# A change to a kernel

A Trainium2 kernel in raw Bass for eight cores. Each change is traced through the code before it is run; then its result is given, and at the end why.

## The inputs

From the reference program:

~~~python
D_MODEL = 1024
BATCH = 8
SEQ = 2048
DEPTH = 2
DEC_BATCH = 128
DEC_SEQ = 1
PAST_LEN = 8192
N_A_LAYERS = DEPTH // 2
N_B_LAYERS = DEPTH - N_A_LAYERS
CHUNK = 128
A_WIDTH = 2 * D_MODEL
A_GROUPS = 8
A_GROUP_DIM = A_WIDTH // A_GROUPS
HEAD_DIM = 64
N_HEADS = D_MODEL // HEAD_DIM
N_KV_HEADS = 4
GQA_GROUP = N_HEADS // N_KV_HEADS
WINDOW = 128
Q_BLOCK = 128
ROT_DIM = HEAD_DIM // 4
ROPE_THETA = 500000.0
EPS = 1e-5
BUF_LEN = min(WINDOW, PAST_LEN)
def setup_inputs(seed: int = 0) -> dict:
    key = jax.random.key(seed)
    ks = jax.random.split(key, 20)
    f32 = jnp.float32
    nrm = lambda k, shape, scale: jax.random.normal(k, shape, f32) * scale
    return {
        'x_prompt': nrm(ks[0], (BATCH, SEQ, D_MODEL), 1.0),
        'x_sample': nrm(ks[1], (DEC_BATCH, DEC_SEQ, D_MODEL), 1.0),
        'cache_k': nrm(ks[2], (DEC_BATCH, BUF_LEN, N_KV_HEADS, HEAD_DIM), 1.0),
        'cache_v': nrm(ks[3], (DEC_BATCH, BUF_LEN, N_KV_HEADS, HEAD_DIM), 1.0),
        'norm_a': 1.0 + nrm(ks[4], (N_A_LAYERS, D_MODEL), 0.1),
        'w_in_a': nrm(ks[5], (N_A_LAYERS, D_MODEL, 3 * A_WIDTH), D_MODEL ** -0.5),
        'v_norm_a': 1.0 + nrm(ks[6], (N_A_LAYERS, A_WIDTH), 0.1),
        'w_s_a': nrm(ks[7], (N_A_LAYERS, A_GROUPS, CHUNK, CHUNK), CHUNK ** -0.5),
        'b_s_a': 1.0 + nrm(ks[8], (N_A_LAYERS, A_GROUPS, CHUNK), 0.1),
        'w_out_a': nrm(ks[9], (N_A_LAYERS, A_WIDTH, D_MODEL), A_WIDTH ** -0.5),
        'kv_norm': 1.0 + nrm(ks[10], (D_MODEL,), 0.1),
        'w_kv': nrm(ks[11], (D_MODEL, 2 * N_KV_HEADS * HEAD_DIM), D_MODEL ** -0.5),
        'norm_b': 1.0 + nrm(ks[12], (N_B_LAYERS, D_MODEL), 0.1),
        'w_in_b': nrm(ks[13], (N_B_LAYERS, D_MODEL, 2 * N_HEADS * HEAD_DIM), D_MODEL ** -0.5),
        'sinks_b': nrm(ks[14], (N_B_LAYERS, N_HEADS), 1.0),
        'w_out_b': nrm(ks[15], (N_B_LAYERS, N_HEADS * HEAD_DIM, D_MODEL), (N_HEADS * HEAD_DIM) ** -0.5),
        'final_norm': 1.0 + nrm(ks[16], (D_MODEL,), 0.1),
    }
~~~

## The kernel

This version passes the check below. Parts that the changes do not touch are left out, as marked.

~~~python
import contextlib
import numpy as np
import concourse.bass as bass
import concourse.mybir as mybir
from concourse.bass_utils import run_bass_kernel_spmd
F32 = mybir.dt.float32
BF16 = mybir.dt.bfloat16
AF = mybir.ActivationFunctionType
ALU = mybir.AluOpType
AX = mybir.AxisListType
NCORES = 8
D = 1024
SEQ = 2048
NT = SEQ // 128
NS = 16
AW = 2048
EPS = 1e-5
NEG = -1.0e30
LN2 = 0.6931471805599453
class Region:
    def __init__(self, lo, hi):
        self.lo = lo
        self.hi = hi
    def take(self, n):
        at = self.lo
        self.lo += -(-n // 32) * 32
        assert self.lo <= self.hi, (self.lo, self.hi)
        return at
    def split(self, n):
        at = self.take(n)
        return Region(at, at + n)
class Count:
    def __init__(self, sem):
        self.sem = sem
        self.n = 0
    def up(self, ins):
        ins.then_inc(self.sem, 1)
        self.n += 1
        return self.n
def n_x(blk, c):
    return c + 1 if blk == 0 else 5 + (blk - 1) * 4 + c + 1
def n_v(blk, cb, c):
    return cb * 5 + c + 1 if blk == 0 else 20 + (blk - 1) * 16 + cb * 4 + c + 1
n_h = n_x
def u_hn(blk, c):
    return 2 * blk + c // 2 + 1 + (1 if blk > 0 and c % 2 == 0 else 0)
def n_cc(blk, cc):
    return blk * 16 + cc + 1
def n_z(blk, cc):
    return cc + 1 if blk == 0 else 17 + (blk - 1) * 16 + cc + 1
def n_o(blk, c, db):
    return 2 * c + db + 1 if blk == 0 else 10 + (blk - 1) * 8 + 2 * c + db + 1
def n_b(t):
    return 1 if t == 0 else 2 if t == NT else t + 2
def n_th(t, j):
    return 2 * (n_b(t) - 1) + j + 1
def y_n(t):
    return t + 1
SAMPLE_AT = {1: "tS", 2: "kS0", 3: "kS1", 4: "kS2", 5: "kS3", 6: "sS", 7: "pT", 8: "pm", 9: "oS", 10: "out0", 11: "out1"}
def build_program():
    nc = bass.Bass("TRN2", target_bir_lowering=False)
    V, S, G, P, SP = nc.vector, nc.scalar, nc.gpsimd, nc.tensor, nc.sync
    def din(name, shape):
        return nc.dram_tensor(name, list(shape), F32, kind="ExternalInput").ap()
    def dout(name, shape):
        return nc.dram_tensor(name, list(shape), F32, kind="ExternalOutput").ap()
# ... lines 67 to 97 left out
    nav = dout("nav", [NS, AW])
    h1s = nc.dram_tensor("h1s", [SEQ + 128, D], F32).ap()
    hns = nc.dram_tensor("hns", [SEQ + 128, D], BF16).ap()
    es = contextlib.ExitStack()
    with es:
        base = -(-nc.sbuf_base // 64) * 64
        top = nc.sbuf_top - 64
        es.enter_context(nc.sbuf_tensor("arena", [128, (nc.sbuf_top - base) // 128 * 32], F32))
        def sem(name):
            return es.enter_context(nc.semaphore(name))
        def sb(name, shape, dt, rg):
            n = 4 if dt == F32 else 2
            for s in shape[1:]:
                n *= s
            return nc.alloc_sbuf_tensor_at("sb_" + name, list(shape), dt, offset=rg.take(n))
        rg = Region(base, top)
        rc = rg.split(1408)
        WA = [None] * 12
# ... lines 116 to 119 left out
        bk = [es.enter_context(nc.psum_tensor(f"ps_bk{i}", [128, 512], F32)) for i in range(8)]
        bkT = [b[:].bitcast(BF16).rearrange("p (k t) -> p k t", k=8) for b in bk]
        identb = sb("identb", [128, 128], BF16, rc)
# ... lines 123 to 130 left out
        ssvs = sb("ssvs", [128, 4], F32, rc)
        sv4 = sb("sv4", [128, 4], F32, rc)
        rsv4 = sb("rsv4", [128, 4], F32, rc)
        ssv1 = sb("ssv1", [128, 1], F32, rc)
        tmv = sb("tmv", [128, 1], F32, rc)
        rsv = sb("rsv", [128, 1], F32, rc)
# ... lines 137 to 139 left out
        mhalf = sb("mhalf", [128, 4], F32, rc)
        hTsm = sb("hTsm", [128, 8, NS], BF16, rc)
        ra = Region(rg.lo, top)
        WO = [sb(f"WO{i}", [128, 16, 512], BF16, ra) for i in range(2)]
        wsTm = sb("wsTm", [128, 8, 128], BF16, ra)
        cmask = sb("cmask", [128, 128], BF16, ra)
        btile = sb("btile", [128, 8, 128], BF16, ra)
        bs0 = sb("bs0", [128, 8], F32, ra)
        w00 = sb("w00", [128, 8], F32, ra)
# ... lines 149 to 155 left out
        wsss = sb("wsss", [128, 8, NS], BF16, ra)
# ... lines 157 to 167 left out
        gvrow = wo1f[:, 0:AW]
        vf32 = wo1f[:, AW:2 * AW]
        WB = [WA[4], WA[5], WA[6], WA[7], WA[0]]
        WOB = [WA[8], WA[1]]
# ... lines 172 to 236 left out
        sSb = pD[:, 0:258].rearrange("p (a k) -> p a k", a=2)
        d_ident, d_ga, d_xss, d_gvrow, d_nav = (sem(n) for n in ("d_ident", "d_ga", "d_xss", "d_gvrow", "d_nav"))
        d_small = sem("d_small")
        d_xs = [sem(f"d_xs{i}") for i in range(2)]
        d_x0 = [sem(f"d_x0{i}") for i in range(4)]
        d_wa = [sem(f"d_wa{i}") for i in range(12)]
        d_wo = [sem(f"d_wo{i}") for i in range(2)]
        d_mix = sem("d_mix")
        d_hs = [sem(f"d_hs{i}") for i in range(2)]
        d_h1 = [sem(f"d_h1_{i}") for i in range(2)]
        d_h1s = sem("d_h1s")
        d_hn = [sem(f"d_hn{i}") for i in range(2)]
        d_hTS = sem("d_hTS")
# ... lines 250 to 257 left out
        pe_x, pe_v, pe_g, pe_u, pe_gs, pe_z, pe_o = (sem("pe_" + n) for n in ("x", "v", "g", "u", "gs", "z", "o"))
        act_sq, act_xn = sem("act_sq"), sem("act_xn")
        act_vsq, act_silu, act_vf = sem("act_vsq"), sem("act_silu"), sem("act_vf")
        pool_xm, pool_xr, pool_rv = sem("pool_xm"), sem("pool_xr"), sem("pool_rv")
        dve_xT, dve_v, dve_sv, dve_svm, dve_wss, dve_cm = (
            sem("dve_" + n) for n in ("xT", "v", "sv", "svm", "wss", "cm"))
        dve_y1, dve_zz, dve_h, dve_smp, dve_yTs, dve_nav = (sem("dve_" + n) for n in ("y1", "zz", "h", "smp", "yTs", "nav"))
# ... lines 265 to 279 left out
        w_in_v = w_in_a.rearrange("(k p) c -> p k c", p=128)
        w_out_v = w_out_a.rearrange("(k p) c -> p k c", p=128)
# ... lines 282 to 284 left out
        def sp_program():
            SP.dma_start(out=x0[0][:], in_=xp[0:128, :]).then_inc(d_x0[0], 16)
            SP.dma_start(out=gaT[:], in_=gaT_d[:, :]).then_inc(d_ga, 16)
            SP.dma_start(out=x0[1][:], in_=xp[128:256, :]).then_inc(d_x0[1], 16)
            SP.dma_start(out=x0[2], in_=xp[256:384, :]).then_inc(d_x0[2], 16)
            SP.dma_start(out=x0[3], in_=xp[384:512, :]).then_inc(d_x0[3], 16)
            SP.dma_start(out=hsA[0][0:NS, :], in_=xsm[:, :]).then_inc(d_xss, 16)
            SP.dma_start(out=gvrow[0:NS, :], in_=gv_row.partition_broadcast(NS)).then_inc(d_gvrow, 16)
            SP.dma_start(out=gvT[:], in_=gvT_d[:, :]).then_inc(d_small, 16)
            SP.dma_start(out=bs0[:], in_=bs0_d.partition_broadcast(128)).then_inc(d_small, 16)
            SP.dma_start(out=w00[:], in_=w00_d.partition_broadcast(128)).then_inc(d_small, 16)
            SP.dma_start(out=gkvT[:], in_=gkvT_d[:, :]).then_inc(d_small, 16)
            SP.dma_start(out=gbT[:], in_=gbT_d[:, :]).then_inc(d_small, 16)
            def store_hn(blk, c):
                r0 = SEQ if c == 4 else (blk * 4 + c) * 128
                n = NS if c == 4 else 128
                SP.wait_ge(act_hn, n_h(blk, c))
                SP.dma_start(out=hns[r0:r0 + n, :], in_=hn[c % 2][0:n, :]).then_inc(d_hn[c % 2], 16)
            for blk in range(4):
                if blk > 0:
                    store_hn(blk - 1, 2)
                    store_hn(blk - 1, 3)
                if blk == 0:
                    SP.wait_ge(dve_nav, 1)
                    SP.dma_start(out=nav[:, :], in_=vf32[0:NS, :]).then_inc(d_nav, 16)
                if blk < 3:
                    for c in range(2):
                        r0 = ((blk + 1) * 4 + c) * 128
                        SP.wait_ge(act_xn, n_x(blk, 2 + c))
                        SP.dma_start(out=xs[c][:], in_=xp[r0:r0 + 128, :]).then_inc(d_xs[c], 16)
                for c in range(2):
                    r0 = (blk * 4 + c) * 128
                    if blk == 0:
                        SP.wait_ge(pe_z, n_z(0, 16))
                        SP.wait_ge(act_xn, n_x(0, 4))
                    else:
                        SP.wait_ge(d_h1[c], nth(2 * blk))
# ... lines 322 to 342 left out
            def load_hT(t):
                if t >= 3:
                    SP.wait_ge(pe_b[4], n_b(t - 3))
                SP.dma_start_transpose(out=hTb[t % 3][:], in_=hns[t * 128:(t + 1) * 128, :]).then_inc(d_hTb[t % 3], 16)
                if t >= 3:
                    SP.wait_ge(pool_rot, n_b(t - 3))
                SP.dma_start(out=rope[t % 3][:], in_=rope_d[t * 128:(t + 1) * 128, :]).then_inc(d_rope[t % 3], 16)
            def load_h1(t):
                if t >= 4:
                    SP.wait_ge(act_yn, y_n(t - 4))
                SP.dma_start(out=hsB[t % 4][:], in_=h1s[t * 128:(t + 1) * 128, :]).then_inc(d_hsB[t % 4], 16)
            def store_y(t):
                SP.wait_ge(pool_out, y_n(t))
                SP.dma_start(out=yp[t * 128:(t + 1) * 128, :], in_=yn[t % 2][:]).then_inc(d_y[t % 2], 16)
# ... lines 357 to 376 left out
            for t in range(NT + 2):
# ... lines 378 to 397 left out
                if t == 14:
                    SP.wait_ge(pool_yS, 1)
                    SP.dma_start(out=ysm[:, :], in_=hsS[0:NS, :]).then_inc(d_ys, 16)
            SP.wait_ge(d_nav, 16)
            SP.wait_ge(d_nkp, 32)
            SP.wait_ge(d_cpy, nth(2 * NS))
# ... lines 404 to 407 left out
        def pe_program():
            def x_T(blk, c):
                n = NS if c == 4 else 128
                P.wait_ge(act_xn, n_x(blk, c))
                if n_x(blk, c) == 1:
                    P.wait_ge(d_ident, 16)
                else:
                    P.wait_ge(dve_xT, n_x(blk, c) - 1)
                src = xsn[c % 2]
                for k in range(8):
                    ins = P.transpose(bkT[6][:, k, 0:n], src[0:n, k * 128:(k + 1) * 128], identb[0:n, 0:n])
                ins.then_inc(pe_x, 1)
            def v_part(blk, cb, c):
# ... lines 421 to 423 left out
                if blk == 0 and c == 0:
                    P.wait_ge(d_wa[4 + cb], 16)
                if blk > 0 and cb == 0:
                    P.wait_ge(dve_h, n_o(blk - 1, 2 + c // 2, c % 2))
                    if blk == 1 and c < 2:
                        P.wait_ge(dve_h, n_o(0, 4, c))
                if i > 4:
                    P.wait_ge(dve_v, i - 4)
                n = NS if c == 4 else 128
                pt = bk[(i - 1) % 4]
                for k in range(8):
                    lhs = xTs[:, k, :] if c == 4 else xT[:, k, c * 128:(c + 1) * 128]
                    ins = P.matmul(pt[0:n, :], lhs, WA[4 + cb][:, k, :], start=(k == 0), stop=(k == 7))
                ins.then_inc(pe_v, 1)
            def gate_up(blk, cc):
                co = (cc % 4) * 128
                wu, wg = WA[cc // 4], WA[8 + cc // 4]
                pg, pu = bk[cc % 2], bk[2 + cc % 2]
                if blk == 0 and cc % 4 == 0:
                    P.wait_ge(d_wa[8 + cc // 4], 16)
                if cc < 2:
                    P.wait_ge(dve_v, n_v(blk, 3, 4 if blk == 0 else 3))
                else:
                    P.wait_ge(act_silu, n_cc(blk, cc - 2) + (1 if blk else 0))
                for k in range(8):
                    ins = P.matmul(pg[:], wg[:, k, co:co + 128], xT[:, k, :], start=(k == 0), stop=(k == 7))
                ins.then_inc(pe_g, 1)
                if blk == 0 and cc % 4 == 0:
                    P.wait_ge(d_wa[cc // 4], 16)
                if cc >= 2:
                    P.wait_ge(dve_y1, n_cc(blk, cc - 2))
                for k in range(8):
                    ins = P.matmul(pu[:], wu[:, k, co:co + 128], xT[:, k, :], start=(k == 0), stop=(k == 7))
                ins.then_inc(pe_u, 1)
                if blk == 0:
                    for o, w in ((0, wg), (16 * NS, wu)):
# ... lines 460 to 463 left out
            def mix(blk, cc):
                pz = bk[4 + cc % 2]
                if cc == 0:
                    P.wait_ge(dve_wss, blk + 1)
                if cc >= 2:
                    P.wait_ge(dve_zz, n_cc(blk, cc - 2))
                for c in range(4):
                    ins = P.matmul(pz[:, c * 128:(c + 1) * 128], vraw[c][:, cc * 128:(cc + 1) * 128], wss[c][:, cc // 2, :],
                                   start=True, stop=True)
                ins.then_inc(pe_z, 1)
            def out_part(blk, c, db):
                i = n_o(blk, c, db)
                n = NS if c == 4 else 128
                pt = bk[(2 * c + db) % 4]
                if c < 2:
                    if 2 * c + db < 2:
                        P.wait_ge(act_silu, n_cc(blk, 15) + (1 if blk else 0))
                    else:
                        P.wait_ge(dve_y1, n_cc(blk, 15))
                else:
                    P.wait_ge(dve_h, i - 4)
                if blk == 0 and c == 0:
                    P.wait_ge(d_wo[db], 16)
                if c == 4 and db == 0:
                    P.wait_ge(dve_yTs, 1)
                for cc in range(16):
                    if c == 0 and db == 0:
                        P.wait_ge(pool_y, n_cc(blk, cc))
                    lhs = yTs[:, cc, :] if c == 4 else yT[:, cc, c * 128:(c + 1) * 128]
                    ins = P.matmul(pt[0:n, :], lhs, WO[db][:, cc, :], start=(cc == 0), stop=(cc == 15))
                ins.then_inc(pe_o, 1)
            for blk in range(4):
# ... lines 496 to 513 left out
                if blk == 0:
                    P.wait_ge(dve_smp, 2)
                    P.wait_ge(dve_zz, n_cc(0, 14))
                    for cc in range(16):
                        ins = P.matmul(bk[4][:, cc * NS:(cc + 1) * NS], vraws[0:NS, cc * 128:(cc + 1) * 128],
                                       wsss[0:NS, cc // 2, :], start=True, stop=True)
                    ins.then_inc(pe_z, 1)
                for c in range(4):
                    out_part(blk, c, 0)
                    if blk < 3 and c != 1:
                        x_T(blk + 1, c)
                    out_part(blk, c, 1)
                    if blk < 3 and c == 0:
                        x_T(blk + 1, 1)
# ... lines 528 to 578 left out
            def k_T(t):
                P.wait_ge(pool_rot, n_b(t))
                P.wait_ge(act_kx, n_b(t))
                P.wait_ge(act_b2, n_b(t))
                for p in range(2):
                    ins = P.transpose(bkT[7][:, p, :], qk[t % 2][:, 16 + 2 * p:18 + 2 * p, :].rearrange("p h d -> p (h d)"), identb[:])
                ins.then_inc(pe_kT, 1)
            def q_T(t):
                P.wait_ge(pool_rot, n_b(t))
                P.wait_ge(act_b2, n_b(t))
                P.wait_ge(act_b1, n_b(t))
                P.wait_ge(dve_sg, n_th(NT if t == 0 else t, 0))
                for m in range(8):
                    ins = P.transpose(bkT[4][:, m, :], qk[t % 2][:, 2 * m:2 * m + 2, :].rearrange("p h d -> p (h d)"), identb[:])
                ins.then_inc(pe_qT, 1)
# ... lines 594 to 609 left out
            def p_T(s):
                P.wait_ge(act_e, s + 1)
                if s == 0:
                    P.wait_ge(dve_h, n_o(3, 3, 1))
                elif (s - 1) % 4 == 3:
                    P.wait_ge(act_PT, s // 4)
                else:
                    P.wait_ge(dve_PT, (s - 1) // 4 * 3 + (s - 1) % 4 + 1)
                for h in range(4):
                    for b in range(2):
                        ins = P.transpose(bkT[2][:, 2 * h + b, :], Pb[s % 2][:, h, b * 128:(b + 1) * 128], identb[:])
                ins.then_inc(pe_PT, 1)
# ... lines 622 to 637 left out
            def og_T(t):
                P.wait_ge(pool_og, 2 * t + 2)
                if t + 2 < NT:
                    P.wait_ge(act_b1, n_b(t + 2))
                if t > 0:
                    P.wait_ge(dve_add, 2 * (t - 1) + 1)
                for m in range(8):
                    ins = P.transpose(bkT[6][:, m, :], og[t % 2][:, m * 128:(m + 1) * 128], identb[:])
                ins.then_inc(pe_ogT, 1)
            def out(t, db):
                P.wait_ge(act_ogT, t + 1)
                if t == 0:
                    P.wait_ge(d_wa[8 if db == 0 else 1], 32)
                if db == 1:
                    if t + 2 < NT:
                        P.wait_ge(dve_qT, t + 3)
                    else:
                        P.wait_ge(dve_add, 2 * (t - 1) + 2)
                for m in range(8):
                    ins = P.matmul([pC, pA][db][:], ogT[t % 2][:, m, :], WOB[db][:, m, :], start=(m == 0), stop=(m == 7))
                ins.then_inc(pe_out, 1)
# ... lines 659 to 774 left out
            def x_norm(blk, c):
                n = NS if c == 4 else 128
                src = hsA[0] if c == 4 else x0[c] if blk == 0 else xs[c % 2]
                S.wait_ge(pool_xr, n_x(blk, c))
                S.activation(out=xsn[c % 2][0:n, :], in_=src[0:n, :], func=AF.Copy, scale=rsx[0:n, c % 2:c % 2 + 1]).then_inc(act_xn, 1)
# ... lines 780 to 795 left out
            def h_norm(blk, c):
                i = n_h(blk, c)
                n = NS if c == 4 else 128
                S.wait_ge(dve_h, n_o(blk, c, 1))
                if u_hn(blk, c) > 1:
                    S.wait_ge(d_hn[c % 2], nth(u_hn(blk, c) - 1))
                S.activation(out=hn[c % 2][0:n, :], in_=hsA[c % 2][0:n, :], func=AF.Square, accum_out=ssh[0:n, :]).then_inc(act_hsq, 1)
                S.wait_ge(pool_rs, i)
                S.activation(out=hn[c % 2][0:n, :], in_=hsA[c % 2][0:n, :], func=AF.Copy, scale=rsh[0:n, 0:1]).then_inc(act_hn, 1)
# ... lines 805 to 872 left out
            def tanh(t, j):
                n = NS if t == NT else 128
                S.wait_ge(pe_b[3 + j], n_b(t))
                if n_b(t) > 1:
                    S.wait_ge(dve_sg, n_th(t, j) - 2)
                S.activation(out=th[j][0:n, :], in_=pj[3 + j][0:n, :], func=AF.Tanh, scale=0.5).then_inc(act_th, 1)
            def exps(t, g):
                s = 4 * t + g
                S.wait_ge(dve_nm, s + 1)
                if s >= 2:
                    S.wait_ge(pe_PT, s - 1)
                for h in range(4):
                    ins = S.activation(out=Pb[s % 2][:, h, :], in_=Sm[s % 2][:, h, :], func=AF.Exp, scale=-1.0,
                                       bias=nm[t % 2][:, 4 * g + h:4 * g + h + 1])
                ins.then_inc(act_e, 1)
            def sink_e(t, half):
                hs = slice(8 * half, 8 * half + 8)
                S.wait_ge(pool_sm, 2 * t + half + 1)
                if t >= 2:
                    S.wait_ge(dve_den, 2 * (t - 2) + half + 1)
                S.activation(out=esk[t % 2][:, hs], in_=sm[t % 2][:, hs], func=AF.Exp).then_inc(act_es, 1)
            def y_sq(t):
                S.wait_ge(dve_add, 2 * t + 2)
                if t >= 2:
                    S.wait_ge(d_y[t % 2], nth(t // 2))
                S.activation(out=yn[t % 2][:], in_=hsB[t % 4][:], func=AF.Square, accum_out=ssy[:]).then_inc(act_ysq, 1)
            def y_norm(t):
                S.wait_ge(pool_yr, t + 1)
                S.activation(out=yn[t % 2][:], in_=hsB[t % 4][:], func=AF.Copy, scale=rsy[:, 0:1]).then_inc(act_yn, 1)
            def og_T(t):
                S.wait_ge(pe_ogT, t + 1)
                if t >= 2:
                    S.wait_ge(pe_out, 2 * (t - 2) + 2)
                S.activation(out=ogT[t % 2][:], in_=bkT[6], func=AF.Copy).then_inc(act_ogT, 1)
# ... lines 907 to 961 left out
        def dve_program():
            def x_T(blk, c):
                n = NS if c == 4 else 128
                dst = xTs[:] if c == 4 else xT[:, :, c * 128:(c + 1) * 128]
                V.wait_ge(pe_x, n_x(blk, c))
                if blk == 0 and c == 0:
                    V.wait_ge(d_ga, 16)
                V.tensor_tensor(out=dst, in0=bkT[6][:, :, 0:n], in1=gaT[:].unsqueeze(2).broadcast_to([128, 8, n]),
                                op=ALU.mult).then_inc(dve_xT, 1)
            def v_cast(blk, cb, c):
                i = n_v(blk, cb, c)
                cs = slice(cb * 512, (cb + 1) * 512)
                V.wait_ge(act_vsq, i)
                if c == 4:
                    V.tensor_copy(out=vraws[0:NS, cs], in_=bk[(i - 1) % 4][0:NS, :]).then_inc(dve_v, 1)
                else:
                    V.tensor_copy(out=vraw[c][:, cs], in_=bk[(i - 1) % 4][:]).then_inc(dve_v, 1)
            def zz(blk, cc):
                V.wait_ge(pe_z, n_z(blk, cc))
                if n_cc(blk, cc) > 2:
                    V.wait_ge(pool_y, n_cc(blk, cc) - 2)
                if blk > 0 and cc == 0:
                    V.wait_ge(d_hn[1], nth(u_hn(blk - 1, 3)))
                V.scalar_tensor_tensor(
                    out=zzb[cc % 2][:].rearrange("p (c i) -> p c i", c=4),
                    in0=bk[4 + cc % 2][:].rearrange("p (c i) -> p c i", c=4), scalar=gvT[:, cc:cc + 1],
                    in1=btile[:, cc // 2, :].unsqueeze(1).broadcast_to([128, 4, 128]),
                    op0=ALU.mult, op1=ALU.add).then_inc(dve_zz, 1)
            def h_add(blk, c, db):
                n = NS if c == 4 else 128
                hc = slice(db * 512, (db + 1) * 512)
                V.wait_ge(pe_o, n_o(blk, c, db))
                if db == 0:
                    if c == 4:
                        V.wait_ge(d_xss, 32)
                    else:
                        V.wait_ge(d_hs[c % 2], nth(2 * blk + c // 2 + 1))
                hb = hsA[0] if c == 4 else hsA[c % 2]
                V.tensor_tensor(out=hb[0:n, hc], in0=bk[(2 * c + db) % 4][0:n, :], in1=hb[0:n, hc],
                                op=ALU.add).then_inc(dve_h, 1)
            def fold(j):
                V.wait_ge(d_wa[(4, 5, 6, 7, 0)[j]], 32)
                if j == 0:
                    V.wait_ge(d_small, 80)
                for k in range(8):
                    gb, gk = gbT[:, k:k + 1], gkvT[:, k:k + 1]
                    w = WB[j]
                    if j == 0:
                        wq = w[:, k, 0:320].rearrange("p (x c) -> p x c", x=2)[:, :, 0:128]
                        V.tensor_scalar(out=wq, in0=wq, scalar1=gb, scalar2=None, op0=ALU.mult)
                        V.tensor_scalar(out=w[:, k, 128:160], in0=w[:, k, 128:160], scalar1=gk, scalar2=None, op0=ALU.mult)
                        ins = V.tensor_scalar(out=w[:, k, 288:512], in0=w[:, k, 288:512], scalar1=gk, scalar2=None, op0=ALU.mult)
                    elif j <= 2:
                        V.tensor_scalar(out=w[:, k, 0:384], in0=w[:, k, 0:384], scalar1=gb, scalar2=None, op0=ALU.mult)
                        ins = V.tensor_scalar(out=w[:, k, 384:512], in0=w[:, k, 384:512], scalar1=gk, scalar2=None, op0=ALU.mult)
                    else:
                        ins = V.tensor_scalar(out=w[:, k, :], in0=w[:, k, :], scalar1=gb, scalar2=None, op0=ALU.mult)
                ins.then_inc(dve_wg, 1)
            for blk in range(4):
                if blk == 0:
                    for c in range(5):
                        x_T(0, c)
                    for c in range(5):
                        v_cast(0, 0, c)
                    V.wait_ge(d_mix, 48)
                    V.tensor_tensor(out=wsTm[:], in0=wsTm[:], in1=cmask[:].unsqueeze(1).broadcast_to([128, 8, 128]),
                                    op=ALU.mult).then_inc(dve_cm, 1)
                    for cb in range(1, 4):
                        for c in range(5):
                            v_cast(0, cb, c)
                else:
                    for cb in range(4):
                        for c in range(4):
                            v_cast(blk, cb, c)
                V.wait_ge(act_vsq, n_v(blk, 3, 4 if blk == 0 else 3))
                n = blk + 1 + (1 if blk else 0)
                V.reduce_sum(out=sv4[:], in_=ssv[:].rearrange("p (c b) -> p c b", c=4), axis=AX.X).then_inc(dve_sv, 1)
                V.wait_ge(dve_sv, n)
                V.tensor_scalar(out=sv4[:], in0=sv4[:], scalar1=1.0 / AW, scalar2=EPS, op0=ALU.mult,
                                op1=ALU.add).then_inc(dve_svm, 1)
                V.wait_ge(pool_rv, n)
                if blk == 0:
                    V.wait_ge(dve_cm, 1)
                for c in range(4):
                    ins = V.tensor_scalar(out=wss[c][:], in0=wsTm[:], scalar1=rsv4[:, c:c + 1], scalar2=None, op0=ALU.mult)
                ins.then_inc(dve_wss, 1)
                if blk == 0:
                    V.reduce_sum(out=ssv1[0:NS, :], in_=ssvs[0:NS, :], axis=AX.X).then_inc(dve_sv, 1)
                    V.wait_ge(dve_sv, 2)
                    V.tensor_scalar(out=tmv[0:NS, :], in0=ssv1[0:NS, :], scalar1=1.0 / AW, scalar2=EPS, op0=ALU.mult,
                                    op1=ALU.add).then_inc(dve_svm, 1)
                    V.wait_ge(pool_rv, 2)
                    V.wait_ge(d_small, 80)
                    V.wait_ge(d_gvrow, 16)
                    V.tensor_tensor(out=wsss[0:NS], in0=identb[0:NS, 0:NS].unsqueeze(1).broadcast_to([NS, 8, NS]),
                                    in1=w00[0:NS].unsqueeze(2).broadcast_to([NS, 8, NS]), op=ALU.mult).then_inc(dve_smp, 1)
                    V.wait_ge(dve_smp, 1)
                    V.tensor_scalar(out=wsss[0:NS], in0=wsss[0:NS], scalar1=rsv[0:NS, 0:1], scalar2=None,
                                    op0=ALU.mult).then_inc(dve_smp, 1)
                    V.wait_ge(act_vf, 4)
                    V.scalar_tensor_tensor(out=vf32[0:NS, :], in0=vf32[0:NS, :], scalar=rsv[0:NS, 0:1], in1=gvrow[0:NS, :],
                                           op0=ALU.mult, op1=ALU.mult).then_inc(dve_nav, 1)
                for cc in range(16):
                    V.wait_ge(pe_u, n_cc(blk, cc))
                    V.wait_ge(act_silu, n_cc(blk, cc) + (1 if blk else 0))
                    V.tensor_tensor(out=yT[:, cc, :], in0=bk[2 + cc % 2][:], in1=sgb[cc % 2][:], op=ALU.mult).then_inc(dve_y1, 1)
                    if cc > 0:
                        zz(blk, cc - 1)
                    if blk == 3 and cc in (8, 12):
                        fold(cc // 4 - 2)
                zz(blk, 15)
                if blk == 0:
                    w = 16 * NS
                    v3 = lambda ap: ap.rearrange("p (c t) -> p c t", c=16)
                    V.wait_ge(act_silu, 17)
                    V.tensor_tensor(out=sgb[0][:, 0:w], in0=bk[7][:, w:2 * w], in1=sgb[0][:, 0:w], op=ALU.mult).then_inc(dve_smp, 1)
                    V.wait_ge(pe_z, n_z(0, 16))
                    V.wait_ge(pool_y, 15)
                    V.tensor_tensor(out=v3(zzb[0][:, 0:w]), in0=v3(bk[4][:, 0:w]),
                                    in1=gvT[:].unsqueeze(2).broadcast_to([128, 16, NS]), op=ALU.mult).then_inc(dve_smp, 1)
                    V.wait_ge(dve_smp, 4)
                    V.tensor_tensor(out=zzb[0][:, 0:w].rearrange("p (g r) -> p g r", g=8),
                                    in0=zzb[0][:, 0:w].rearrange("p (g r) -> p g r", g=8),
                                    in1=bs0[:].unsqueeze(2).broadcast_to([128, 8, 2 * NS]), op=ALU.add).then_inc(dve_smp, 1)
                    V.wait_ge(dve_smp, 5)
                    V.tensor_tensor(out=yTs[:].rearrange("p c t -> p (c t)"), in0=zzb[0][:, 0:w], in1=sgb[0][:, 0:w],
                                    op=ALU.mult).then_inc(dve_yTs, 1)
                for c in range(4):
                    h_add(blk, c, 0)
                    if blk < 3 and c != 1:
                        x_T(blk + 1, c)
                    h_add(blk, c, 1)
                    if blk < 3 and c == 0:
                        x_T(blk + 1, 1)
# ... lines 1096 to 1100 left out
            def gate(t, j):
                n = NS if t == NT else 128
                dst = sgS if t == NT else sg[t % 2]
                cs = slice(512 * j, 512 * j + 512)
                V.wait_ge(act_th, n_th(t, j))
                if 2 <= t < NT:
                    V.wait_ge(pool_sgr, 2 * (t - 2) + j + 1)
                V.scalar_tensor_tensor(out=dst[0:n, cs], in0=th[j][0:n, :], scalar=1.0, in1=pj[3 + j][0:n, :], op0=ALU.add,
                                       op1=ALU.mult).then_inc(dve_sg, 1)
            def k_T(t):
                V.wait_ge(pe_kT, t + 1)
                if t == 0:
                    V.wait_ge(pool_set, 1)
                if t >= 2:
                    V.wait_ge(pe_S, 4 * (t - 2) + 4)
                V.tensor_copy(out=kTr[:, :, t % 3, :], in_=bkT[7][:, 0:2, :]).then_inc(dve_kT, 1)
            def q_T(t):
                V.wait_ge(pe_qT, t + 1)
                if t >= 2:
                    V.wait_ge(pe_S, 4 * (t - 2) + 4)
                V.tensor_copy(out=qT[t % 2][:], in_=bkT[4]).then_inc(dve_qT, 1)
# ... lines 1122 to 1134 left out
            def p_T(s):
                V.wait_ge(pe_PT, s + 1)
                if s >= 2:
                    V.wait_ge(pe_PV, s - 1)
                V.tensor_copy(out=PTb[s % 2][:], in_=bkT[2]).then_inc(dve_PT, 1)
# ... lines 1140 to 1154 left out
            def add(t, db):
                hc = slice(db * 512, (db + 1) * 512)
                V.wait_ge(pe_out, 2 * t + db + 1)
                if db == 0:
                    V.wait_ge(d_hsB[t % 4], nth(t // 4 + 1))
                V.tensor_tensor(out=hsB[t % 4][:, hc], in0=[pC, pA][db][:], in1=hsB[t % 4][:, hc], op=ALU.add).then_inc(dve_add, 1)
# ... lines 1161 to 1222 left out
            V.tensor_scalar(out=sinkl[:], in0=sink[:], scalar1=LN2, scalar2=None, op0=ALU.add)
            V.tensor_scalar(out=sinkcn[:], in0=sinkc[:], scalar1=-1.0, scalar2=None, op0=ALU.mult).then_inc(dve_set, 1)
            for t in (0, NT):
                gate(t, 0)
# ... lines 1227 to 1254 left out
        def pool_program():
            def load_wa(i):
                G.dma_start(out=WA[i][:], in_=w_in_v[:, :, i * 512:(i + 1) * 512]).then_inc(d_wa[i], 16)
            def x_rs(blk, c):
                i = n_x(blk, c)
                n = NS if c == 4 else 128
                G.wait_ge(act_sq, i)
                col = slice(c % 2, c % 2 + 1)
                G.tensor_scalar(out=tmx[0:n, col], in0=ssx[0:n, col], scalar1=1.0 / D, scalar2=EPS, op0=ALU.mult,
                                op1=ALU.add).then_inc(pool_xm, 1)
                G.wait_ge(pool_xm, i)
                G.tensor_tensor(out=rsx[0:n, col], in0=tmx[0:n, col], in1=mhalf[0:n, 0:1], op=ALU.pow).then_inc(pool_xr, 1)
            def v_rs(blk):
                G.wait_ge(dve_svm, blk + 1 + (1 if blk else 0))
                G.tensor_tensor(out=rsv4[:], in0=sv4[:], in1=mhalf[:], op=ALU.pow).then_inc(pool_rv, 1)
            G.memset(mhalf[:], -0.5).then_inc(pool_c, 1)
            G.dma_start(out=identb[:], in_=ident_d[:, :]).then_inc(d_ident, 16)
            load_wa(4)
            load_wa(5)
            G.wait_ge(pool_c, 1)
            x_rs(0, 0)
            load_wa(6)
            x_rs(0, 1)
            load_wa(7)
            x_rs(0, 2)
            G.dma_start(out=cmask[:], in_=cmask_d[:, :]).then_inc(d_mix, 16)
            G.dma_start(out=wsTm[:].rearrange("p g i -> p (g i)"), in_=wsT_d[:, :]).then_inc(d_mix, 16)
            x_rs(0, 3)
            G.dma_start(out=btile[:].rearrange("p g i -> p (g i)"), in_=bs_d.partition_broadcast(128)).then_inc(d_mix, 16)
            load_wa(0)
            x_rs(0, 4)
            for i in (8, 1, 9, 2, 10, 3, 11):
                load_wa(i)
            G.dma_start(out=WO[0][:], in_=w_out_v[:, :, 0:512]).then_inc(d_wo[0], 16)
            v_rs(0)
            G.wait_ge(dve_svm, 2)
            G.tensor_tensor(out=rsv[0:NS, :], in0=tmv[0:NS, :], in1=mhalf[0:NS, 0:1], op=ALU.pow).then_inc(pool_rv, 1)
            G.wait_ge(d_nav, 16)
            G.dma_start(out=WO[1][:], in_=w_out_v[:, :, 512:1024]).then_inc(d_wo[1], 16)
            def h_rs(blk, c):
                i = n_h(blk, c)
                n = NS if c == 4 else 128
                G.wait_ge(act_hsq, i)
                G.tensor_scalar(out=msh[0:n, :], in0=ssh[0:n, :], scalar1=1.0 / D, scalar2=EPS, op0=ALU.mult,
                                op1=ALU.add).then_inc(pool_ms, 1)
                G.wait_ge(pool_ms, i)
                G.tensor_tensor(out=rsh[0:n, :], in0=msh[0:n, :], in1=mhalf[0:n, 0:1], op=ALU.pow).then_inc(pool_rs, 1)
            def mul_y(blk, cc):
                G.wait_ge(dve_zz, n_cc(blk, cc))
                G.tensor_tensor(out=yT[:, cc, :], in0=zzb[cc % 2][:], in1=yT[:, cc, :], op=ALU.mult).then_inc(pool_y, 1)
            for blk in range(4):
                if blk > 0:
                    v_rs(blk)
                if blk == 3:
                    G.wait_ge(pe_v, n_v(3, 3, 3))
                    for j in range(4):
                        G.dma_start(out=WB[j][:], in_=w_b_v[:, :, j * 512:(j + 1) * 512]).then_inc(d_wa[4 + j], 16)
                for cc in range(16):
                    if cc > 0:
                        mul_y(blk, cc - 1)
                    if blk < 3 and cc in (5, 9):
                        x_rs(blk + 1, cc // 4 - 1)
                    if blk == 3 and cc == 4:
                        G.wait_ge(pe_u, n_cc(3, 3))
                        G.dma_start(out=WB[4][:], in_=w_b_v[:, :, 2048:2560]).then_inc(d_wa[0], 16)
                        G.wait_ge(pe_g, n_cc(3, 3))
                        G.dma_start(out=WOB[0][:], in_=w_outb_v[:, :, 0:512]).then_inc(d_wa[8], 16)
                    if blk == 3 and cc == 8:
                        G.wait_ge(pe_u, n_cc(3, 7))
                        G.dma_start(out=WOB[1][:], in_=w_outb_v[:, :, 512:1024]).then_inc(d_wa[1], 16)
                mul_y(blk, 15)
                for c in range(4):
                    t = blk * 4 + c
                    if blk < 3 and c < 2:
                        x_rs(blk + 1, c + 2)
                    G.wait_ge(dve_h, n_o(blk, c, 1))
                    G.dma_start(out=h1s[t * 128:(t + 1) * 128, :], in_=hsA[c % 2][:]).then_inc(d_h1[c % 2], 16)
                    h_rs(blk, c)
                if blk == 0:
                    G.wait_ge(dve_h, n_o(0, 4, 1))
                    G.dma_start(out=h1s[SEQ:SEQ + NS, :], in_=hsA[0][0:NS, :]).then_inc(d_h1s, 16)
                    h_rs(0, 4)
            G.wait_ge(pe_o, n_o(3, 3, 1))
            G.memset(kTr[:, :, 2, :], 0.0)
            G.memset(va[2][:, :, 0:64], 0.0)
# ... lines 1340 to 1342 left out
            def rotary(t):
# ... lines 1344 to 1354 left out
                G.tensor_tensor(out=rA[0:n].rearrange("p x h d -> p (x h) d"), in0=x[0:n].rearrange("p (h d) -> p h d", d=8),
                                in1=rp[0:n, 0:8].unsqueeze(1).broadcast_to([n, 40, 8]), op=ALU.mult).then_inc(pool_ra, 1)
                for w in range(2):
                    G.tensor_tensor(out=rB[0:n, w], in0=x[0:n, 160 * w:160 * w + 160].rearrange("p (h d) -> p h d", d=8),
# ... lines 1359 to 1367 left out
            def sink_m(t, half):
                hs = slice(8 * half, 8 * half + 8)
                G.wait_ge(dve_nm, 4 * t + 2 * half + 2)
                if t >= 2:
                    G.wait_ge(act_es, 2 * (t - 2) + half + 1)
                G.tensor_tensor(out=sm[t % 2][:, hs], in0=nm[t % 2][:, hs], in1=sinkl[:, hs], op=ALU.add).then_inc(pool_sm, 1)
            def weigh(t, half):
                i = 2 * t + half + 1
# ... lines 1376 to 1391 left out
            def y_rs(t):
                G.wait_ge(act_ysq, t + 1)
                G.tensor_scalar(out=msy[:], in0=ssy[:], scalar1=1.0 / D, scalar2=EPS, op0=ALU.mult, op1=ALU.add).then_inc(pool_ym, 1)
                G.wait_ge(pool_ym, t + 1)
                G.tensor_tensor(out=rsy[:], in0=msy[:], in1=mhalf[:, 0:1], op=ALU.pow).then_inc(pool_yr, 1)
            def y_out(t):
                G.wait_ge(act_yn, t + 1)
                if t == 0:
                    G.wait_ge(d_gf, 16)
                G.tensor_tensor(out=yn[t % 2][:], in0=yn[t % 2][:], in1=gfrow[:], op=ALU.mult).then_inc(pool_out, 1)
# ... lines 1402 to 1456 left out
    cmask = (j <= i).astype(np.float32)
# ... lines 1458 to 1464 left out
def _head_order():
    return np.array([4 * (2 * (c // 4) + half) + c % 4 for c in range(8) for half in range(2)])
_NC_CACHE = {}
def kernel(x_prompt, x_sample, cache_k, cache_v, norm_a, w_in_a, v_norm_a, w_s_a, b_s_a, w_out_a,
# ... lines 1469 to 1480 left out
    shared = dict(
# ... lines 1482 to 1486 left out
        w00=f(np.asarray(w_s_a)[0, :, 0, 0]), bs=f(np.asarray(b_s_a)[0].reshape(-1)),
        bs0=f(np.asarray(b_s_a)[0, :, 0]), sinks=f(np.asarray(sinks_b).reshape(-1)[ho]),
        sinkc=f(np.tile(np.asarray(sinks_b).reshape(-1)[ho].reshape(2, 8).T, (NS, 1))),
# ... lines 1490 to 1506 left out
    R = res.results
# ... lines 1508 to 1513 left out
    nav = np.concatenate([R[c]["nav"] for c in range(NCORES)]).reshape(1, 128, 1, AW).astype(np.float32)
    return (y_prompt, y_sample, nk_p, nv_p, nk_s, nv_s, nav)
~~~

## The check

Each version is built for the chip and then run in the instruction-level simulator with its race detector on. The run must end, and the outputs must be finite and agree with the reference within bounds. A version can fail by a data race, a semaphore race, a deadlock, NaN or inf, wrong values, a read of memory that it has not written, or a refusal by the build. The simulator fills memory that was never written with NaN and refuses most reads of bytes that still belong to an earlier tile.

## Change 1, to the kernel above

~~~diff
--- before.py
+++ after.py
@@ -49,6 +49,8 @@
 def n_z(blk, cc):
     return cc + 1 if blk == 0 else 17 + (blk - 1) * 16 + cc + 1
 def n_o(blk, c, db):
+    if blk == 0 and c < 2:
+        return 2 * db + c + 1
     return 2 * c + db + 1 if blk == 0 else 10 + (blk - 1) * 8 + 2 * c + db + 1
 def n_b(t):
     return 1 if t == 0 else 2 if t == NT else t + 2
@@ -240,6 +242,7 @@
         d_xs = [sem(f"d_xs{i}") for i in range(2)]
         d_x0 = [sem(f"d_x0{i}") for i in range(4)]
         d_wa = [sem(f"d_wa{i}") for i in range(12)]
+        d_wa8b, d_wa0b = sem("d_wa8b"), sem("d_wa0b")
         d_wo = [sem(f"d_wo{i}") for i in range(2)]
         d_mix = sem("d_mix")
         d_hs = [sem(f"d_hs{i}") for i in range(2)]
@@ -289,6 +292,7 @@
             SP.dma_start(out=x0[2], in_=xp[256:384, :]).then_inc(d_x0[2], 16)
             SP.dma_start(out=x0[3], in_=xp[384:512, :]).then_inc(d_x0[3], 16)
             SP.dma_start(out=hsA[0][0:NS, :], in_=xsm[:, :]).then_inc(d_xss, 16)
+            SP.wait_ge(d_wa[4], 16)
             SP.dma_start(out=gvrow[0:NS, :], in_=gv_row.partition_broadcast(NS)).then_inc(d_gvrow, 16)
             SP.dma_start(out=gvT[:], in_=gvT_d[:, :]).then_inc(d_small, 16)
             SP.dma_start(out=bs0[:], in_=bs0_d.partition_broadcast(128)).then_inc(d_small, 16)
@@ -305,13 +309,15 @@
                     store_hn(blk - 1, 2)
                     store_hn(blk - 1, 3)
                 if blk == 0:
-                    SP.wait_ge(dve_nav, 1)
-                    SP.dma_start(out=nav[:, :], in_=vf32[0:NS, :]).then_inc(d_nav, 16)
+                    SP.wait_ge(pe_v, n_v(0, 3, 4))
                 if blk < 3:
                     for c in range(2):
                         r0 = ((blk + 1) * 4 + c) * 128
                         SP.wait_ge(act_xn, n_x(blk, 2 + c))
                         SP.dma_start(out=xs[c][:], in_=xp[r0:r0 + 128, :]).then_inc(d_xs[c], 16)
+                if blk == 0:
+                    SP.wait_ge(dve_nav, 1)
+                    SP.dma_start(out=nav[:, :], in_=vf32[0:NS, :]).then_inc(d_nav, 16)
                 for c in range(2):
                     r0 = (blk * 4 + c) * 128
                     if blk == 0:
@@ -441,6 +447,8 @@
                 pg, pu = bk[cc % 2], bk[2 + cc % 2]
                 if blk == 0 and cc % 4 == 0:
                     P.wait_ge(d_wa[8 + cc // 4], 16)
+                if blk == 0 and cc == 2:
+                    P.wait_ge(d_wa8b, 16)
                 if cc < 2:
                     P.wait_ge(dve_v, n_v(blk, 3, 4 if blk == 0 else 3))
                 else:
@@ -450,6 +458,8 @@
                 ins.then_inc(pe_g, 1)
                 if blk == 0 and cc % 4 == 0:
                     P.wait_ge(d_wa[cc // 4], 16)
+                if blk == 0 and cc == 2:
+                    P.wait_ge(d_wa0b, 16)
                 if cc >= 2:
                     P.wait_ge(dve_y1, n_cc(blk, cc - 2))
                 for k in range(8):
@@ -472,7 +482,6 @@
                                    start=True, stop=True)
                 ins.then_inc(pe_z, 1)
             def out_part(blk, c, db):
-                i = n_o(blk, c, db)
                 n = NS if c == 4 else 128
                 pt = bk[(2 * c + db) % 4]
                 if c < 2:
@@ -481,7 +490,7 @@
                     else:
                         P.wait_ge(dve_y1, n_cc(blk, 15))
                 else:
-                    P.wait_ge(dve_h, i - 4)
+                    P.wait_ge(dve_h, n_o(blk, c - 2, db))
                 if blk == 0 and c == 0:
                     P.wait_ge(d_wo[db], 16)
                 if c == 4 and db == 0:
@@ -518,7 +527,14 @@
                         ins = P.matmul(bk[4][:, cc * NS:(cc + 1) * NS], vraws[0:NS, cc * 128:(cc + 1) * 128],
                                        wsss[0:NS, cc // 2, :], start=True, stop=True)
                     ins.then_inc(pe_z, 1)
-                for c in range(4):
+                if blk == 0:
+                    out_part(0, 0, 0)
+                    x_T(1, 0)
+                    out_part(0, 1, 0)
+                    out_part(0, 0, 1)
+                    x_T(1, 1)
+                    out_part(0, 1, 1)
+                for c in range(2 if blk == 0 else 0, 4):
                     out_part(blk, c, 0)
                     if blk < 3 and c != 1:
                         x_T(blk + 1, c)
@@ -1017,15 +1033,28 @@
                     else:
                         ins = V.tensor_scalar(out=w[:, k, :], in0=w[:, k, :], scalar1=gb, scalar2=None, op0=ALU.mult)
                 ins.then_inc(dve_wg, 1)
+            def sample_v():
+                V.reduce_sum(out=ssv1[0:NS, :], in_=ssvs[0:NS, :], axis=AX.X).then_inc(dve_sv, 1)
+                V.wait_ge(dve_sv, 2)
+                V.tensor_scalar(out=tmv[0:NS, :], in0=ssv1[0:NS, :], scalar1=1.0 / AW, scalar2=EPS, op0=ALU.mult,
+                                op1=ALU.add).then_inc(dve_svm, 1)
+                V.wait_ge(pool_rv, 2)
+                V.wait_ge(d_small, 80)
+                V.wait_ge(d_gvrow, 16)
+                V.tensor_tensor(out=wsss[0:NS], in0=identb[0:NS, 0:NS].unsqueeze(1).broadcast_to([NS, 8, NS]),
+                                in1=w00[0:NS].unsqueeze(2).broadcast_to([NS, 8, NS]), op=ALU.mult).then_inc(dve_smp, 1)
+                V.wait_ge(dve_smp, 1)
+                V.tensor_scalar(out=wsss[0:NS], in0=wsss[0:NS], scalar1=rsv[0:NS, 0:1], scalar2=None,
+                                op0=ALU.mult).then_inc(dve_smp, 1)
+                V.wait_ge(act_vf, 4)
+                V.scalar_tensor_tensor(out=vf32[0:NS, :], in0=vf32[0:NS, :], scalar=rsv[0:NS, 0:1], in1=gvrow[0:NS, :],
+                                       op0=ALU.mult, op1=ALU.mult).then_inc(dve_nav, 1)
             for blk in range(4):
                 if blk == 0:
                     for c in range(5):
                         x_T(0, c)
                     for c in range(5):
                         v_cast(0, 0, c)
-                    V.wait_ge(d_mix, 48)
-                    V.tensor_tensor(out=wsTm[:], in0=wsTm[:], in1=cmask[:].unsqueeze(1).broadcast_to([128, 8, 128]),
-                                    op=ALU.mult).then_inc(dve_cm, 1)
                     for cb in range(1, 4):
                         for c in range(5):
                             v_cast(0, cb, c)
@@ -1039,34 +1068,23 @@
                 V.wait_ge(dve_sv, n)
                 V.tensor_scalar(out=sv4[:], in0=sv4[:], scalar1=1.0 / AW, scalar2=EPS, op0=ALU.mult,
                                 op1=ALU.add).then_inc(dve_svm, 1)
+                if blk == 0:
+                    V.wait_ge(d_mix, 48)
+                    V.tensor_tensor(out=wsTm[:], in0=wsTm[:], in1=cmask[:].unsqueeze(1).broadcast_to([128, 8, 128]),
+                                    op=ALU.mult).then_inc(dve_cm, 1)
+                    V.wait_ge(dve_cm, 1)
                 V.wait_ge(pool_rv, n)
-                if blk == 0:
-                    V.wait_ge(dve_cm, 1)
                 for c in range(4):
                     ins = V.tensor_scalar(out=wss[c][:], in0=wsTm[:], scalar1=rsv4[:, c:c + 1], scalar2=None, op0=ALU.mult)
                 ins.then_inc(dve_wss, 1)
-                if blk == 0:
-                    V.reduce_sum(out=ssv1[0:NS, :], in_=ssvs[0:NS, :], axis=AX.X).then_inc(dve_sv, 1)
-                    V.wait_ge(dve_sv, 2)
-                    V.tensor_scalar(out=tmv[0:NS, :], in0=ssv1[0:NS, :], scalar1=1.0 / AW, scalar2=EPS, op0=ALU.mult,
-                                    op1=ALU.add).then_inc(dve_svm, 1)
-                    V.wait_ge(pool_rv, 2)
-                    V.wait_ge(d_small, 80)
-                    V.wait_ge(d_gvrow, 16)
-                    V.tensor_tensor(out=wsss[0:NS], in0=identb[0:NS, 0:NS].unsqueeze(1).broadcast_to([NS, 8, NS]),
-                                    in1=w00[0:NS].unsqueeze(2).broadcast_to([NS, 8, NS]), op=ALU.mult).then_inc(dve_smp, 1)
-                    V.wait_ge(dve_smp, 1)
-                    V.tensor_scalar(out=wsss[0:NS], in0=wsss[0:NS], scalar1=rsv[0:NS, 0:1], scalar2=None,
-                                    op0=ALU.mult).then_inc(dve_smp, 1)
-                    V.wait_ge(act_vf, 4)
-                    V.scalar_tensor_tensor(out=vf32[0:NS, :], in0=vf32[0:NS, :], scalar=rsv[0:NS, 0:1], in1=gvrow[0:NS, :],
-                                           op0=ALU.mult, op1=ALU.mult).then_inc(dve_nav, 1)
                 for cc in range(16):
                     V.wait_ge(pe_u, n_cc(blk, cc))
                     V.wait_ge(act_silu, n_cc(blk, cc) + (1 if blk else 0))
                     V.tensor_tensor(out=yT[:, cc, :], in0=bk[2 + cc % 2][:], in1=sgb[cc % 2][:], op=ALU.mult).then_inc(dve_y1, 1)
                     if cc > 0:
                         zz(blk, cc - 1)
+                    if blk == 0 and cc == 1:
+                        sample_v()
                     if blk == 3 and cc in (8, 12):
                         fold(cc // 4 - 2)
                 zz(blk, 15)
@@ -1086,7 +1104,14 @@
                     V.wait_ge(dve_smp, 5)
                     V.tensor_tensor(out=yTs[:].rearrange("p c t -> p (c t)"), in0=zzb[0][:, 0:w], in1=sgb[0][:, 0:w],
                                     op=ALU.mult).then_inc(dve_yTs, 1)
-                for c in range(4):
+                if blk == 0:
+                    h_add(0, 0, 0)
+                    x_T(1, 0)
+                    h_add(0, 1, 0)
+                    h_add(0, 0, 1)
+                    x_T(1, 1)
+                    h_add(0, 1, 1)
+                for c in range(2 if blk == 0 else 0, 4):
                     h_add(blk, c, 0)
                     if blk < 3 and c != 1:
                         x_T(blk + 1, c)
@@ -1277,20 +1302,18 @@
             x_rs(0, 1)
             load_wa(7)
             x_rs(0, 2)
+            G.dma_start(out=WA[8][:, :, 0:256], in_=w_in_v[:, :, 4096:4352]).then_inc(d_wa[8], 16)
+            G.dma_start(out=WA[0][:, :, 0:256], in_=w_in_v[:, :, 0:256]).then_inc(d_wa[0], 16)
+            x_rs(0, 3)
             G.dma_start(out=cmask[:], in_=cmask_d[:, :]).then_inc(d_mix, 16)
             G.dma_start(out=wsTm[:].rearrange("p g i -> p (g i)"), in_=wsT_d[:, :]).then_inc(d_mix, 16)
-            x_rs(0, 3)
             G.dma_start(out=btile[:].rearrange("p g i -> p (g i)"), in_=bs_d.partition_broadcast(128)).then_inc(d_mix, 16)
-            load_wa(0)
             x_rs(0, 4)
-            for i in (8, 1, 9, 2, 10, 3, 11):
+            G.dma_start(out=WA[8][:, :, 256:512], in_=w_in_v[:, :, 4352:4608]).then_inc(d_wa8b, 16)
+            G.dma_start(out=WA[0][:, :, 256:512], in_=w_in_v[:, :, 256:512]).then_inc(d_wa0b, 16)
+            for i in (9, 1, 10, 2, 11, 3):
                 load_wa(i)
             G.dma_start(out=WO[0][:], in_=w_out_v[:, :, 0:512]).then_inc(d_wo[0], 16)
-            v_rs(0)
-            G.wait_ge(dve_svm, 2)
-            G.tensor_tensor(out=rsv[0:NS, :], in0=tmv[0:NS, :], in1=mhalf[0:NS, 0:1], op=ALU.pow).then_inc(pool_rv, 1)
-            G.wait_ge(d_nav, 16)
-            G.dma_start(out=WO[1][:], in_=w_out_v[:, :, 512:1024]).then_inc(d_wo[1], 16)
             def h_rs(blk, c):
                 i = n_h(blk, c)
                 n = NS if c == 4 else 128
@@ -1303,15 +1326,20 @@
                 G.wait_ge(dve_zz, n_cc(blk, cc))
                 G.tensor_tensor(out=yT[:, cc, :], in0=zzb[cc % 2][:], in1=yT[:, cc, :], op=ALU.mult).then_inc(pool_y, 1)
             for blk in range(4):
-                if blk > 0:
-                    v_rs(blk)
+                v_rs(blk)
                 if blk == 3:
                     G.wait_ge(pe_v, n_v(3, 3, 3))
                     for j in range(4):
                         G.dma_start(out=WB[j][:], in_=w_b_v[:, :, j * 512:(j + 1) * 512]).then_inc(d_wa[4 + j], 16)
                 for cc in range(16):
+                    if blk == 0 and cc == 2:
+                        G.wait_ge(dve_svm, 2)
+                        G.tensor_tensor(out=rsv[0:NS, :], in0=tmv[0:NS, :], in1=mhalf[0:NS, 0:1], op=ALU.pow).then_inc(pool_rv, 1)
                     if cc > 0:
                         mul_y(blk, cc - 1)
+                    if blk == 0 and cc == 4:
+                        G.wait_ge(d_nav, 16)
+                        G.dma_start(out=WO[1][:], in_=w_out_v[:, :, 512:1024]).then_inc(d_wo[1], 16)
                     if blk < 3 and cc in (5, 9):
                         x_rs(blk + 1, cc // 4 - 1)
                     if blk == 3 and cc == 4:
~~~

### Trace

**Step 1. The hunks in order.**
- `n_o`: block 0, c<2 gets `2 * db + c + 1`. Used for `pe_o` and `dve_h`.
- New semaphores `d_wa8b` and `d_wa0b`.
- SP: `wait_ge(d_wa[4], 16)` ahead of `gvrow` and the five `d_small` loads. The nav store moves behind the two `xs` loads, which now wait on `pe_v`.
- PE `gate_up`: two waits at cc == 2. `out_part`: the bank wait becomes `n_o(blk, c - 2, db)`. Block 0 gets a new tile order.
- DVE: the sample block becomes `sample_v()`, called at cc == 1 of block 0. The `cmask` multiply moves behind the `sv4` scale. Block 0 `h_add` and `x_T` are reordered.
- Pool: WA[8] and WA[0] are loaded in halves and earlier. `v_rs(0)`, `rsv` and the WO[1] load move into the block loop.

**Step 2. Do the new `n_o` numbers match issue order?** Block 0 gives (0,0)=1, (1,0)=2, (0,1)=3, (1,1)=4, then c=2: 5, 6; c=3: 7, 8; c=4: 9, 10. PE issues `out_part(0, 0, 0)`, `(0, 1, 0)`, `(0, 0, 1)`, `(0, 1, 1)`, and the DVE adds follow the same order. `h_norm(0, 0)` and the Pool `h1s` store wait for 3, and both halves of `hsA[0]` are added by then. Tile c=1 waits for 4, the count of its second half. The numbers agree.

**Step 3. PSUM banks under the new order.** `bk[(2 * c + db) % 4]` gives banks 0, 2, 1, 3. Banks 0 and 1 wait on `act_silu` 16; banks 2 and 3 wait on `dve_y1` 16. Tile (2,0) reuses bank 0 and waits for `dve_h` 1; (2,1) reuses bank 1 and waits for 3; (3,0) and (3,1) reuse banks 2 and 3 and wait for 2 and 4; c=4 waits for 5 and 6. In later blocks `n_o(blk, c - 2, db)` equals the old `i - 4`. Each wait covers the last reader of its bank.

**Step 4. Transposes and `hsA` loads in the new order.** `x_T(1, 0)` has number 6 and `x_T(1, 1)` number 7, in that order on both engines. PE's wait of `dve_xT` ≥ 6 for number 7 is met by a DVE instruction queued before `h_add(0, 1, 0)`. That add waits on `d_hs[1]`; the shown head of its load (the rest is left out) waits only on `pe_z` 17 and `act_xn` 5, not on a later add. No cycle is seen in the printed lines.

**Step 5. Half loads of WA[8] and WA[0].** Trips cc=0 and cc=1 read columns 0:256, covered by `d_wa[8]` and `d_wa[0]` at 16. Trip cc=2 starts at column 256 and waits on `d_wa8b` before the gate and `d_wa0b` before the up matmul. The sample matmuls of `gate_up` are partly left out, but they stand after both waits. Columns 4096:4352 and 4352:4608 make up tile 8. The later waits of 32 on `d_wa[8]` and `d_wa[0]` still count two loads each. The halves close.

**Step 6. `cmask` and `wsTm`.** The DVE waits `d_mix` 48, multiplies, waits `dve_cm` 1, then `pool_rv` 1, then scales. The three `d_mix` DMAs are queued on Pool ahead of `v_rs(0)` and need nothing from this multiply. That closes, and it also leaves `btile` landed for every `zz`.

**Step 7. Can `sample_v` deadlock against Pool?** At cc=1 the DVE queues `zz(0, 0)` and then `sample_v`, which raises `dve_svm` to 2 and waits for `pool_rv` 2. Pool runs `v_rs(0)`, then `mul_y(0, 0)` at cc=1, which needs `dve_zz` 1, already queued. At cc=2 it waits `dve_svm` 2 and writes `rsv`, before `mul_y(0, 1)`. At cc=4 it waits `d_nav` 16, which needs SP past `pe_v` 20, `act_xn` 3 and 4 and `dve_nav` 1. None of these needs Pool past cc=4 in the printed lines. Counts: `pool_rv` reads 1, 2, and 3 in block 1, where n = 3. No cycle.

**Step 8. Which waits left with the removed block?** The old block stood before the cc loop and held `V.wait_ge(d_small, 80)`, `V.wait_ge(d_gvrow, 16)` and `V.wait_ge(act_vf, 4)`. Now `d_small` is first waited on inside `sample_v`. The order at cc=1 is:

`zz(blk, cc - 1)` then `if blk == 0 and cc == 1: sample_v()`.

So `zz(0, 0)` is issued before the wait. It reads `scalar=gvT[:, cc:cc + 1]`. The writer is `SP.dma_start(out=gvT[:], in_=gvT_d[:, :]).then_inc(d_small, 16)`. Is the read ordered by something else?

**Step 9. Other paths from the `gvT` DMA to `zz(0, 0)`.** `zz` waits on `pe_z` 1; its `pool_y` and `d_hn` waits do not apply at `n_cc` = 1. Behind `pe_z` 1 stand `dve_wss` 1 and the `vraw` tiles; behind those stand `pool_rv` 1, `d_mix` and the weight loads. The shown lines on PE, Pool and ACT contain no `d_small` wait, and the only other DVE wait on it is in `fold`, in block 3. SP does not wait for its own `d_small` DMAs in the printed lines. `d_gvrow` would not help either, being the count of an earlier DMA, and it too is waited on only inside `sample_v`. The Trainium skill's DMA page states that data is known to have landed only after the full semaphore increment, and that DMAs through one queue are not ordered in completion. Issuing early is therefore no order. In addition, the new `SP.wait_ge(d_wa[4], 16)` delays that load. The write of `gvT` and the read in `zz(0, 0)` are unordered.

From cc=2 on, `zz(0, 1)` and later follow the wait in `sample_v`, so only one read is exposed. `bs0` and `w00` are read after the wait.

**Step 10. Remaining places.** `vf32` and `gvrow` lie in the WO[1] bytes; Pool loads WO[1] after `d_nav` 16, which follows `dve_nav`, so both readers are done. The `xs` loads lost their implied `dve_nav` order, but keep `act_xn` 3 and 4; what shares their bytes is in left-out lines. The aliases of `x0[2]` and `x0[3]` are left out too, so the earlier WA loads cannot be tested against them. New operands are slices of tensors already used on the same engines.

**Step 11. Weighing.** Numbering, banks, half loads and the Pool cycle close. One fault remains: the removed block took the `d_small` wait past the first `zz`, so the `gvT` read has no edge from its DMA. The DMA may well have landed in practice, so values may come out right, but a race detector works on ordering, and this pair lacks it on every schedule. An unseen ACT wait on `d_small` could supply an edge, though nothing printed suggests ACT needs those tensors. The forecast is a data race on `gvT`.

Verdict before the run: it fails with a data race (chance of passing: 8 in 100).

### Result

The version failed with a data race.

~~~text
RaceCondition: Single-core race (core 0)
READ(sb_gvT_57) without proper synchronization with prior op WRITE(sb_gvT_57) that updates d_small to 16, but this READ only waited on d_small >= 0. The prior op is SDMA packets on HWDGE queue of SP (qSPDynamicHW) engines 0,1,2,3,4,5,6,7,8,9,10,11,12,13,14,15 (#7 on engine 0).
Prior Instruction I-208 :  SP DMACopy out=[dt.float32@sb_gvT_57_set:[[16, 128], [1, 16]]] in=[dt.float32@gvT_set:[[16, 128], [1, 16]]] queue=qSPDynamicHW mode=Copy oob_is_err=True cce_op=AluOpType.bypass single_packet=False ant_dge_precooked=True  update:S[d_small]+=16
Current Instruction I-9614 : DVE TensorScalarPtr out=[dt.bfloat16@sb_sgz_101_set+1024:[[2048, 128], [1, 512]]] in=[dt.float32@ps_bk4_set:[[512, 128], [1, 512]], dt.float32@sb_gvT_57_set:[[16, 128], [1, 1]], dt.bfloat16@sb_btile_79_set:[[1024, 128], [0, 4], [1, 128]]] op0=AluOpType.mult reverse0=False op1=AluOpType.add reverse1=False apply_transpose=False is_tensor_scalar_addr=False is_scalar_tensor_tensor=True is_tensor_tensor_scan=False negate_second_output=False  update:S[dve_zz]++1
~~~

## Trying a fix

Steps 8 and 9 found this fault. The message's write of `sb_gvT_57` by I-208 takes `d_small` to 16. The read, I-9614, is the DVE instruction of `zz(0, 0)`, raising `dve_zz`, and it waited only for `d_small >= 0`, because `V.wait_ge(d_small, 80)` now comes later, inside `sample_v()`.

~~~diff
--- before.py
+++ after.py
@@ -994,4 +994,6 @@
                     V.tensor_copy(out=vraw[c][:, cs], in_=bk[(i - 1) % 4][:]).then_inc(dve_v, 1)
             def zz(blk, cc):
+                if blk == 0 and cc == 0:
+                    V.wait_ge(d_small, 80)
                 V.wait_ge(pe_z, n_z(blk, cc))
                 if n_cc(blk, cc) > 2:
~~~

Count 80 needs all five `d_small` loads, `gvT` among them, and every later `zz` follows this wait on the DVE. SP queues the loads after `d_wa[4]` at 16, whose Pool load needs nothing from `zz`, so no cycle arises. `sample_v()` stays where the change put it. The main risk is a second race that the first stop hid, in the reordered nav store, `xs` loads or block 0 tiles, whose ACT side and aliases are partly left out. Chance of passing: 85 in 100.

The patched version passed the check.

The run confirms that the added wait closes the race, and shows no second one behind it; the patched version was not run on a chip. The patch cures the fault at the reader and keeps every line of the change. It gives up that `zz(0, 0)` may run while a `d_small` load is in flight. The same wait ahead of the `cc` loop would also do. The wait on 80 inside `sample_v()` is now redundant.

## Why change 1 failed

A read of DMA-loaded data can be ordered by a wait for the full count ahead of it on its own engine, or by such a wait on another engine from which a chain of waits leads to the read; here `zz(0, 0)` had neither, and nothing else ordered it. The Trainium skill's DMA page gives the rule: only the full increment shows that data has landed. Before the change, the sample block ahead of the `cc` loop held that wait, and DVE program order covered each `zz`. On a chip the read is equally unordered, so stale `gvT` is possible, though the load probably lands long before.

The trace in hindsight. Steps 8 and 9 decided the verdict and hold. Step 1 is wrong in one detail: only the first halves of WA[8] and WA[0] are queued earlier, while the second half of WA[0] is queued later than before, after `x_rs(0, 4)`.

Steps 4, 9, 10 and 11 rested partly on left-out lines: the rest of the `d_hs` loads, an unseen ACT wait, and the aliases of `x0[2]`, `x0[3]` and `xs`. The message settles the ACT doubt. The patched version keeps the new tile order, the half loads and the later nav store, so in the simulator the doubts of steps 4 and 10 bring no failure.

To carry over. When a block of code is moved later on an engine, list every wait inside it and check each instruction that now runs ahead of it for operands those waits covered, small DMA-loaded scalars included.
